# A change to a kernel

A Trainium2 kernel in raw Bass. Each change is traced through the code before it is run; then its result is given, and at the end why.

## The inputs

From the reference program:

~~~python
D_MODEL = 2048
BATCH = 1
SEQ = 256
DEPTH = 2
N_MIXERS = 4
DEEPNORM_ALPHA = (2.0 * DEPTH) ** 0.25
DEEPNORM_BETA = (8.0 * DEPTH) ** -0.25
LN_EPS = 1e-5
D_FF = 4 * D_MODEL
NEG_INF = -1e30
LRU_WIDTH = D_MODEL
LRU_BLOCKS = 8
LRU_BLOCK_W = LRU_WIDTH // LRU_BLOCKS
CONV_WIDTH = 4
LRU_C = 8.0
ATTN_HEAD_DIM = 128
ATTN_HEADS = D_MODEL // ATTN_HEAD_DIM
MOBA_BLOCK = 256
MOBA_TOPK = 3
MOBA_Q_CHUNK = 16
ROPE_THETA = 500000.0
ROPE_DIM = ATTN_HEAD_DIM // 4
RWKV_HEAD_DIM = 64
RWKV_HEADS = D_MODEL // RWKV_HEAD_DIM
RWKV_DECAY_LORA = 96
RWKV_AAA_LORA = 96
RWKV_GATE_LORA = 256
RWKV_LNX_EPS = 64e-5
POOL_WINDOWS = (2, 4, 8, 16)
POOL_GROUPS = len(POOL_WINDOWS)
POOL_GROUP_W = D_MODEL // POOL_GROUPS
kernel_name = "hybrid_rglru_moba_rwkv7_pool_deepnorm"
~~~

The reference program's inputs, by name, type and shape:

~~~text
x: float32 [1, 256, 2048]
ln_g: float32 [2, 2, 2048]
ln_b: float32 [2, 2, 2048]
mlp_w1: float32 [2, 2048, 8192]
mlp_w2: float32 [2, 8192, 2048]
rg_w_in: float32 [1, 2048, 4096]
rg_conv_w: float32 [1, 4, 2048]
rg_conv_b: float32 [1, 2048]
rg_gate_a_w: float32 [1, 8, 256, 256]
rg_gate_a_b: float32 [1, 8, 256]
rg_gate_x_w: float32 [1, 8, 256, 256]
rg_gate_x_b: float32 [1, 8, 256]
rg_lambda: float32 [1, 2048]
rg_w_out: float32 [1, 2048, 2048]
moba_w_qkv: float32 [1, 2048, 6144]
moba_w_out: float32 [1, 2048, 2048]
rwkv_mu: float32 [0, 6, 2048]
rwkv_w_rkv: float32 [0, 3, 2048, 2048]
rwkv_w0: float32 [0, 2048]
rwkv_w_w1: float32 [0, 2048, 96]
rwkv_w_w2: float32 [0, 96, 2048]
rwkv_a0: float32 [0, 2048]
rwkv_a_w1: float32 [0, 2048, 96]
rwkv_a_w2: float32 [0, 96, 2048]
rwkv_g_w1: float32 [0, 2048, 256]
rwkv_g_w2: float32 [0, 256, 2048]
rwkv_k_k: float32 [0, 2048]
rwkv_k_a: float32 [0, 2048]
rwkv_r_k: float32 [0, 32, 64]
rwkv_lnx_g: float32 [0, 2048]
rwkv_lnx_b: float32 [0, 2048]
rwkv_w_out: float32 [0, 2048, 2048]
pool_w: float32 [0, 4, 512, 512]
pool_scale: float32 [0, 2048]
~~~

## The kernel

This version passes the check below. Parts that the changes do not touch are left out, as marked.

~~~python
from contextlib import ExitStack
import numpy as np
import concourse.bass as bass
from concourse import mybir
F32 = mybir.dt.float32
F32R = mybir.dt.float32r
ALU = mybir.AluOpType
ACT = mybir.ActivationFunctionType
AX_X = mybir.AxisListType.X
P = 128
T = 256
D = 2048
NC = D // P
HALVES = T // P
GROUP = 4
NG = NC // GROUP
COLS = GROUP * P
KCH = 2
BLOCKS = NC // KCH
# ... lines 20 to 22 left out
AHEAD = 7
D_FF = 8192
SLABS = D_FF // D
# ... lines 26 to 29 left out
ROPE_HALF = 16
# ... lines 31 to 40 left out
B_QKV = B_MLP0 + 2 * SLABS * NG * BLOCKS
B_MO = B_QKV + 3 * NG * BLOCKS
# ... lines 43 to 47 left out
LATE = AHEAD + BLOCKS - 1
START = AHEAD + 2
NEXT = LATE + 3
# ... lines 51 to 54 left out
MOVES = 16 * GROUP * GROUP
PV_AT = BLOCKS + 1
W2_ORDER = [(t, kb) for lo, hi in ((0, HELD), (HELD, BLOCKS)) for t in range(2) for kb in range(lo, hi)]
W2_DONE = [W2_ORDER.index((t, BLOCKS - 1)) + 1 for t in range(2)]
C_LNG, C_LNB, C_CONVW, C_CONVB, C_BA, C_BX, C_LAM = 0, 64, 128, 192, 208, 224, 240
def build_trunk(nc, x, ln_g, ln_b, mlp_w1, mlp_w2, rg_w_in, rg_conv_w, rg_conv_b, rg_gate_a_w,
                rg_gate_a_b, rg_gate_x_w, rg_gate_x_b, rg_lambda, rg_w_out, moba_w_qkv, moba_w_out,
                rope, out):
    with ExitStack() as ctx:
        def sb(name, shape, dt=F32):
            return ctx.enter_context(nc.sbuf_tensor(name, shape, dt))
        def sem(name):
            return ctx.enter_context(nc.semaphore(name))
        xin = sb("xin", [P, NC, 2, T], F32R)
        hid = sb("hid", [P, NC, 2, T], F32R)
        gate = sb("gate", [P, NC * T])
        f1 = sb("f1", [P, NC * T])
        f2 = sb("f2", [P, NC * T])
        f3 = sb("f3", [P, NC * T])
        wst = sb("wst", [P, STAGE, BLK])
        wh = sb("wh", [P, SPLITS, BLK], F32R)
        wl = sb("wl", [P, SPLITS, BLK], F32R)
        prm = sb("prm", [P, 256])
        ident = sb("ident", [P, P])
# ... lines 79 to 85 stand in the diff
        tok = sb("tok", [P, 3, HALVES])
        stat = sb("stat", [P, 4, 8])
        ps = ctx.enter_context(nc.psum_tensor("ps", [P, 8, 512], F32))
        u3 = f1[:, :].rearrange("p (c t) -> p c t", t=T)
        r3 = f2[:, :].rearrange("p (c t) -> p c t", t=T)
        i3 = f3[:, :].rearrange("p (c t) -> p c t", t=T)
        acc = gate[:, :].rearrange("p (c t) -> p c t", t=T)
# ... lines 93 to 104 stand in the diff
        prob_quad = f2[:, 0:1536].rearrange("p (i n) -> p i n", i=GROUP)
        probt = f2[:, 1536:3072].rearrange("p (h n) -> p h n", n=3 * P)
        res = f1[:, :].rearrange("p (a n) -> p a n", a=HALVES)
        gain_row, bias_row = gate[:, 0:D], gate[:, D:2 * D]
        diag = f2[:, 0:4 * P].rearrange("p (h k n) -> p h k n", h=HALVES, k=2)
        norm_t = f3[:, :].rearrange("p (c t) -> p c t", t=T)
# ... lines 111 to 116 left out
        prm_loaded = sem("prm_loaded")
        wh_done = sem("wh_done")
        wl_done = sem("wl_done")
        mm_done = sem("mm_done")
# ... lines 121 to 159 left out
        ln_inv = sem("ln_inv")
        z_dve = sem("z_dve")
        z_pool = sem("z_pool")
        v_done = sem("v_done")
        x_hi = sem("x_hi")
        h0_ready = sem("h0_ready")
# ... lines 166 to 171 stand in the diff
        bias_ready = sem("bias_ready")
        exp_done = sem("exp_done")
        p_ready = sem("p_ready")
        v_stored = sem("v_stored")
        p_moved = sem("p_moved")
        pt_ready = sem("pt_ready")
# ... lines 178 to 181 left out
        q_ready = sem("q_ready")
        out_shift = sem("out_shift")
        diag_ready = sem("diag_ready")
        out_sum = sem("out_sum")
        out_act = sem("out_act")
        out_done = sem("out_done")
# ... lines 188 to 196 stand in the diff
            return ps[:, 4 + k % 4, :].rearrange("p (c t) -> p c t", t=T)
        def cols_of(w, first):
            return w.rearrange("(b k p) n -> b p k n", k=KCH, p=P)[:, :, :, bass.ds(first, COLS)]
        block = ctx.enter_context(nc.Block())
        @block.sync
        def _(sp):
            def load_block(src, kb, b):
                slot = kb % STAGE
                if b is not None:
                    sp.wait_ge(wl_done, b - (STAGE - 1))
                sp.dma_start(wst[:, slot, :].rearrange("p (k n) -> p k n", k=KCH), src)\
                  .then_inc(stage_full[slot], 16)
            def load_turn(w, col, b, also={}):
                col = sp.snap(col)
                src = cols_of(w, col)
                for kb in range(BLOCKS):
                    if kb in also:
                        also[kb]()
                    load_block(src[kb], kb, b + kb)
            w_in = rg_w_in[0]
            first = cols_of(w_in, D)
            x_src = x[0].rearrange("(a p) n -> p a n", p=P)
            for kb in range(BLOCKS):
                pair = slice(kb * KCH * P, (kb + 1) * KCH * P)
                sp.dma_start(res[:, :, pair], x_src[:, :, pair]).then_inc(x_loaded[kb], 16)
                if kb > 1:
                    load_block(first[kb], kb, None if kb < STAGE else kb)
            for dst, src in ((f2[0:64, 0:P], ln_g.rearrange("a b (c p) -> (a b c) p", p=P)),
                             (f2[64:128, 0:P], ln_b.rearrange("a b (c p) -> (a b c) p", p=P)),
                             (f2[0:64, P:2 * P], rg_conv_w.rearrange("l k (c p) -> (l k c) p", p=P)),
                             (f2[64:80, P:2 * P], rg_conv_b.rearrange("l (c p) -> (l c) p", p=P)),
# ... lines 228 to 234 stand in the diff
            for gb in range(BLOCKS):
                w = (rg_gate_a_w, rg_gate_x_w)[(gb // 2) % 2]
                n0 = (gb // 4) * 4 + (gb % 2) * 2
                sp.wait_ge(wl_done, B_GATES + gb - (STAGE - 1))
                sp.dma_start(wst[:, gb % STAGE, :].rearrange("p (k n) -> p k n", n=LRU_W),
                             w[0, n0:n0 + 2].rearrange("n (k p) v -> p (n k) v", p=P))\
                  .then_inc(stage_full[gb % STAGE], 16)
            with sp.Fori(0, NG) as t:
                load_turn(w_in, t * COLS, B_G + t * BLOCKS)
            load_turn(rg_w_out[0], 0, B_RO)
            sp.wait_ge(h_ready, NG)
            for g in range(NG):
                cols = slice(g * COLS, (g + 1) * COLS)
                sp.dma_start(res[:, :, cols], x_src[:, :, cols]).then_inc(x_again[g], 16)
            with sp.Fori(1, NG) as t:
                load_turn(rg_w_out[0], t * COLS, B_RO + t * BLOCKS)
            def load_rows(n):
                if n == 0:
                    sp.wait_ge(pair_ready, R_RO + BLOCKS)
                else:
                    sp.wait_ge(prepped, NG * (n + 1))
                for dst, src in ((gain_row, ln_g), (bias_row, ln_b)):
                    sp.dma_start(dst, src[n // 2, n % 2:n % 2 + 1, :].to_broadcast([P, D]))\
                      .then_inc(rows_loaded, 16)
            def load_mlp(layer, b0, sq0, free):
                w2 = mlp_w2[layer].rearrange("(s r) n -> s r n", r=D)
                def squares_out(s, t):
                    sp.wait_ge(psum_free, free + s * (2 * NG) + t + 1)
                    for i in range(GROUP):
                        sp.dma_start(to_quad[i], sqr[i * 32:(i + 1) * 32, :, :]).then_inc(sq_out, 16)
                def squares_back(s, t):
                    sp.wait_ge(sq_out, (sq0 + s * NG + t + 1) * (16 * GROUP))
                    sp.dma_start(quad, by_quad.rearrange("p (i n) -> p i n", i=GROUP)).then_inc(sq_back, 16)
                def load_w2(s, t, b):
                    slab = sp.snap(s + 0)
                    col = sp.snap(t * COLS)
                    for kb in range(BLOCKS):
                        src = w2[bass.ds(slab, 1), kb * KCH * P:(kb + 1) * KCH * P, bass.ds(col, COLS)]
                        load_block(src.rearrange("s (k p) n -> p (s k) n", p=P), kb, b + kb)
                def load_w2_pair(s, b, also):
                    slab = sp.snap(s + 0)
                    for n, (t, kb) in enumerate(W2_ORDER):
                        if n in also:
                            also[n]()
                        src = w2[bass.ds(slab, 1), kb * KCH * P:(kb + 1) * KCH * P, t * COLS:(t + 1) * COLS]
                        load_block(src.rearrange("s (k p) n -> p (s k) n", p=P), n, b + n)
                with sp.Fori(0, SLABS) as s:
                    def squares(t):
                        return {2: lambda: squares_out(s, t), 3: lambda: squares_back(s, t)}
                    with sp.Fori(0, 2) as t:
                        load_turn(mlp_w1[layer], s * D + t * COLS, b0 + s * SLAB_BLOCKS + t * BLOCKS)
                    for t in range(2, NG):
                        load_turn(mlp_w1[layer], s * D + t * COLS, b0 + s * SLAB_BLOCKS + t * BLOCKS, squares(t - 2))
                    bw = b0 + NG * BLOCKS + s * SLAB_BLOCKS
                    load_w2_pair(s, bw, {**squares(2), **{BLOCKS + n: f for n, f in squares(3).items()}})
                    with sp.Fori(2, NG) as t:
                        load_w2(s, t, bw + t * BLOCKS)
            load_rows(0)
            load_mlp(0, B_MLP0, 0, T_MLP0)
            def move_qk(g, part):
# ... lines 295 to 301 stand in the diff
                for dst, src in part_moves(prob_quad, prob_out, (0, 1)):
                    sp.dma_start(dst, src).then_inc(p_moved, 16)
            for g in range(NG):
                k_before = {2: lambda: move_qk(g - 1, 1)} if g else {}
                p_before = {3: lambda: move_p(g - 1)} if g else {}
                for part, also in enumerate((k_before, p_before, {2: lambda: move_qk(g, 0)})):
                    load_turn(moba_w_qkv[0], part * D + g * COLS, B_QKV + (3 * g + part) * BLOCKS, also)
# ... lines 309 to 315 left out
            with sp.Fori(2, NG) as t:
                load_turn(moba_w_out[0], t * COLS, B_MO + t * BLOCKS)
            load_mlp(1, B_MLP1, SLABS * NG, T_MLP1)
            for h in range(HALVES):
                for g in range(1, NG):
                    sp.wait_ge(out_done, h * (NG - 1) + g)
                    cols = slice(g * COLS, (g + 1) * COLS)
                    sp.dma_start(out[0, h * P:(h + 1) * P, cols], res[:, h, cols]).then_inc(stored, 16)
            sp.wait_ge(stored, 16 * HALVES * NG)
        @block.gpsimd
        def _(pool):
# ... lines 327 to 332 left out
            for lo, base, n in ((0, 0, P), (P, P, 2 * P)):
                pool.affine_select(out=maskt[:, lo:lo + n], in_=maskt[:, lo:lo + n],
                                   compare_op=ALU.is_ge, fill=NEG, base=base,
                                   pattern=[[-1, n]], channel_multiplier=1).then_inc(consts, 1)
            for n in range(3):
                for g in (2, 3):
                    cols = slice(g * COLS, (g + 1) * COLS)
                    pool.wait_ge(ln_inv, 2 * n + 1)
                    pool.tensor_scalar(res[:, 0, cols], res[:, 0, cols], mv[:, 0, 0:1], rstd[:, 0:1],
                                       ALU.subtract, ALU.mult).then_inc(z_pool, 1)
        @block.tensor
        def _(pe):
            one_by_one = [(n, low) for n in range(GROUP) for low in range(2)]
            by_twos = [(n, low) for m in range(0, GROUP, 2) for low in range(2) for n in (m, m + 1)]
            def turn(src, half, b, ready, between={}, halved=False):
                dst = banks(half)
                for kb in range(BLOCKS):
# ... lines 350 to 356 left out
                    for c in range(kb * KCH, (kb + 1) * KCH):
# ... lines 358 to 360 left out
                        for n, low in (by_twos if kb == 0 else one_by_one):
                            w = slice(c % KCH * COLS + n * P, c % KCH * COLS + (n + 1) * P)
                            if low:
                                mm = pe.matmul(dst[:, n, 0:T], wl[:, s, w], src[:, c, 0, :],
                                               start=False, stop=(c == NC - 1))
                            else:
                                pe.matmul(dst[:, n, :], wh[:, s, w], src[:, c, :, :], start=(c == 0), stop=False)
                    mm.then_inc(mm_done, 1)
            def token_step(src, first, a, c, part, low, at=None):
                s = (c // KCH if at is None else at) % SPLITS
                w = slice(c % KCH * COLS, (c % KCH + 1) * COLS)
                dst = ps[:, first + a, :]
# ... lines 373 to 375 left out
            def token_turn(src, first, b, ready, between={}):
                for kb in range(BLOCKS):
# ... lines 378 to 385 left out
                    mm.then_inc(mm_done, 1)
            def last_token_turn(b, ready, n):
                for a in range(HALVES):
                    for kb in range(BLOCKS):
# ... lines 390 to 395 left out
                        if a == 1:
                            mm.then_inc(mm_done, 1)
# ... lines 398 to 415 left out
            def parameters():
                pe.wait_ge(prm_loaded, 16 * 8)
# ... lines 418 to 434 left out
            for gt in range(4):
                dst = banks(gt % 2)
# ... lines 437 to 440 left out
                for half in range(2):
                    gb = 2 * gt + half
                    pe.wait_ge(pair_ready, R_CONV + 4 * (gt // 2) + 2 * half + 2)
# ... lines 444 to 457 left out
                    mm.then_inc(mm_done, 1)
# ... lines 459 to 497 left out
            def begun_token_turn(n, b, ready):
                for kb in range(BLOCKS):
# ... lines 500 to 508 left out
                    mm.then_inc(mm_done, 1)
            def scores(g):
                S = banks(1)
                pe.wait_ge(qk_ready, 2 * g + 2)
# ... lines 513 to 518 left out
            def weighted(g):
                pe.wait_ge(pt_ready, g + 1)
# ... lines 521 to 527 left out
            def output_sums(free):
# ... lines 529 to 531 left out
                for h in range(HALVES):
                    pe.matmul(ps[:, h, :], ident[:, :], bias_row[:, 0:COLS], start=True, stop=False)
                for h in range(HALVES):
                    pe.wait_ge(diag_ready, 2 * h + 2)
                    pe.matmul(ps[:, h, :], diag[:, h, 0, :], res[:, h, 0:COLS], start=False, stop=False)
                    pe.matmul(ps[:, h, :], diag[:, h, 1, :], gain_row[:, 0:COLS], start=False, stop=True)\
# ... lines 538 to 547 left out
            def held_pair(src, b, ready, free, between={}):
                for n, (t, kb) in enumerate(W2_ORDER):
# ... lines 550 to 555 left out
                    for c in range(kb * KCH, (kb + 1) * KCH):
                        for part, low in ((0, 0), (1, 0), (0, 1)):
                            for a in range(HALVES):
                                mm = token_step(src, 4 * t, a, c, part, low, n)
                    mm.then_inc(mm_done, 1)
# ... lines 561 to 592 left out
            out_unit(B_RO, R_RO, T_RO, 0)
            mlp(B_MLP0, R_LN0, R_SQ0, T_MLP0, 1)
            for g in range(NG):
                b = B_QKV + 3 * g * BLOCKS
                own, other = 2 * (g % 2), 2 * (1 - g % 2)
                if g == 0:
                    begun_token_turn(1, b, R_LN1)
                else:
                    pe.wait_ge(qk_evict, HALVES * 2 * g)
                    token_turn(xin, own, b, R_LN1)
                    pe.wait_ge(v_stored, g)
                token_turn(xin, other, b + BLOCKS, R_LN1, {1: lambda: weighted(g - 1)} if g else {})
                pe.wait_ge(qk_evict, HALVES * (2 * g + 1))
                token_turn(xin, own, b + 2 * BLOCKS, R_LN1, {BLOCKS - 1: lambda: scores(g)})
            out_unit(B_MO, R_ATT, T_MO, 2)
            mlp(B_MLP1, R_LN2, R_SQ1, T_MLP1, 3)
        @block.scalar
        def _(act):
            def split_hi(b, turn_no, off):
                slot = off % STAGE
                act.wait_ge(stage_full[slot], turn_no * (16 * BLOCKS // STAGE) + 16 * (off // STAGE + 1))
                if not (isinstance(b, int) and b + off < SPLITS):
                    act.wait_ge(mm_done, b + (off - (SPLITS - 1)))
                act.activation(wh[:, off % SPLITS, :], wst[:, slot, :], ACT.Copy).then_inc(wh_done, 1)
            def splits(b, turn_no, lo=AHEAD, hi=AHEAD + BLOCKS):
                for off in range(lo, hi):
                    split_hi(b, turn_no, off)
            def take_hl(half, b, dst, done):
                act.wait_ge(mm_done, b + BLOCKS)
                act.activation(dst, banks(half)[:, :, T:2 * T], ACT.Copy).then_inc(done, 1)
            first = cols_of(rg_w_in[0], D)
            for q, landed in enumerate((first_half, stage_full[0])):
                act.dma_start(wst[:, 0, q * COLS:(q + 1) * COLS], first[0, :, q, :]).then_inc(landed, 16)
            act.dma_start(wst[:, 1, :].rearrange("p (k n) -> p k n", k=KCH), first[1]).then_inc(stage_full[1], 16)
# ... lines 627 to 638 left out
            def conv_hi_part(g):
                act.wait_ge(conv_link, (g + 1) * (CONV - 1))
                rows = slice(g * GROUP, (g + 1) * GROUP)
                act.activation(hid[:, rows, 0, :], acc[:, rows, :], ACT.Copy).then_inc(conv_hi, 1)
            def conv_start(g):
                act.wait_ge(psum_free, T_U + g + 1)
                for c in range(g * GROUP, (g + 1) * GROUP):
                    tap = C_CONVW + (CONV - 1) * NC + c
                    ins = act.activation(acc[:, c, :], u3[:, c, :], ACT.Identity,
                                         scale=prm[:, tap:tap + 1], bias=prm[:, C_CONVB + c:C_CONVB + c + 1])
                ins.then_inc(conv_begun, 1)
            for t in range(NG):
# ... lines 651 to 659 left out
                splits(b, t, AHEAD + CONV if t else BLOCKS, LATE)
                take_hl(t % 2, b, u3[:, t * GROUP:(t + 1) * GROUP, :], hl_copied)
                splits(b, t, LATE)
            conv_start(NG - 1)
            for gt in range(4):
                splits(B_GATES, B_GATES // BLOCKS, AHEAD + 2 * gt, AHEAD + 2 * gt + 1)
                act.wait_ge(mm_done, B_GATES + 2 * gt + 2)
                dst, bias = ((r3, C_BA), (i3, C_BX))[gt % 2]
                for o in range(8):
                    c = (gt // 2) * 8 + o
                    sg = act.activation(dst[:, c, :], banks(gt % 2)[:, o // 2, (o % 2) * T:(o % 2 + 1) * T],
# ... lines 671 to 713 left out
            def norm_value(n, h, g):
                bank = 6 + g % 2 if h == 0 else 4 + g
                act.wait_ge(xt_done, STEPS * (n + 1) + h * NG + g + 1)
                for q in range(GROUP):
                    c = g * GROUP + q
                    gain, bias = C_LNG + n * NC + c, C_LNB + n * NC + c
                    ins = act.activation(norm_t[:, c, h * P:(h + 1) * P], ps[:, bank, q * P:(q + 1) * P], ACT.Identity,
                                         scale=prm[:, gain:gain + 1], bias=prm[:, bias:bias + 1])
                ins.then_inc(v_done, 1)
# ... lines 723 to 727 left out
            def last_pair(b, no, n):
                splits(b, no, START, NEXT - 1)
                b, no = b + BLOCKS, no + 1
                if n == 2:
                    act.wait_ge(prepped, NG * (n + 1))
                    for dst, src in ((gain_row, ln_g), (bias_row, ln_b)):
                        act.dma_start(dst, src[1, 0:1, :].to_broadcast([P, D])).then_inc(rows_loaded, 16)
# ... lines 735 to 745 left out
                if n == 3:
                    output_half(1)
                    for h in range(HALVES):
                        act.wait_ge(out_sum, h + 1)
                        act.activation(res[:, h, 0:COLS], ps[:, h, :], ACT.Copy).then_inc(out_act, 1)
# ... lines 751 to 758 left out
            def out_unit(b0, n):
                if n == 0:
                    act.activation(tok[:, 1, 0:1], eps[:, 0:1], ACT.Sqrt)
                    splits(b0, b0 // BLOCKS, START, NEXT)
                else:
                    splits(b0, b0 // BLOCKS, START, LATE + 2)
                    weighted_hi(NG - 1)
                    act.activation(tok[:, 1, 0:1], eps[:, 0:1], ACT.Sqrt)
                    splits(b0, b0 // BLOCKS, LATE + 2, NEXT)
                splits(b0 + BLOCKS, b0 // BLOCKS + 1, START, NEXT)
                last_pair(b0 + 2 * BLOCKS, b0 // BLOCKS + 2, n)
            def mlp(b0, sq, n):
# ... lines 771 to 773 left out
                def w1_turns(s):
                    for t in range(NG):
                        b, no = b0 + s * SLAB_BLOCKS + t * BLOCKS, b0 // BLOCKS + s * (2 * NG) + t
                        splits(b, no, START, START + 1)
                        if t:
                            squares_hi(s, t - 1)
                        splits(b, no, START + 1, LATE)
                        act.wait_ge(mm_done, b + BLOCKS)
                        if t:
                            act.wait_ge(sq_turned, sq + s * NG + t)
                        for a in range(HALVES):
                            by_part = sqr.rearrange("p q (c a r) -> p a c q r", c=GROUP, a=HALVES)[:, a]
                            by_col = banks(t % 2)[:, a, :].rearrange("p (c q r) -> p c q r", c=GROUP, q=GROUP)
                            act.activation(by_part, by_col, ACT.Relu).then_inc(sq_relu, 1)
                        splits(b, no, LATE, NEXT)
                def w2_turns(s, last):
                    for t in range(last):
                        b, no = b0 + NG * BLOCKS + s * SLAB_BLOCKS + t * BLOCKS, b0 // BLOCKS + NG + s * (2 * NG) + t
                        splits(b, no, START, START + 1)
                        if t == 0:
                            squares_hi(s, NG - 1)
                        splits(b, no, START + 1, NEXT)
# ... lines 796 to 799 left out
                if n == 3:
                    act.wait_ge(prepped, NG * (n + 1))
                    for dst, src in ((gain_row, ln_g), (bias_row, ln_b)):
                        act.dma_start(dst, src[1, 1:2, :].to_broadcast([P, D])).then_inc(rows_loaded, 16)
# ... lines 804 to 808 left out
            mlp(B_MLP0, 0, 1)
            def take_qk(g, part, first):
                act.wait_ge(mm_done, B_QKV + (3 * g + part + 1) * BLOCKS)
                if part == 0 and g:
                    act.wait_ge(pt_ready, g)
                if part:
                    act.wait_ge(qk_moved, MOVES * (2 * g + 1))
                for a in range(HALVES):
                    by_part = qk_out.rearrange("p q (c a r) -> p a c q r", c=GROUP, a=HALVES)[:, a]
                    by_col = ps[:, first + a, :].rearrange("p (c q r) -> p c q r", c=GROUP, q=GROUP)
                    act.activation(by_part, by_col, ACT.Copy).then_inc(qk_evict, 1)
# ... lines 820 to 826 stand in the diff
                for h in range(GROUP):
                    for a, cols in enumerate((slice(0, P), slice(P, 3 * P))):
                        ex = act.activation(prob[:, h, cols], prob[:, h, cols], ACT.Exp, scale=QK_SCALE,
                                            bias=stat[:, h, 2 + a:3 + a], accum_out=stat[:, h, 4 + a:5 + a])
                ex.then_inc(exp_done, 1)
            def move_p(g):
                act.wait_ge(p_ready, g + 1)
                for dst, src in part_moves(prob_quad, prob_out, (2, 3)):
                    act.dma_start(dst, src).then_inc(p_moved, 16)
            def weighted_hi(g):
                act.wait_ge(pv_done, g + 1)
                act.activation(hid[:, g * GROUP:(g + 1) * GROUP, 0, :],
                               ps[:, 6:8, :].rearrange("p b (c t) -> p (b c) t", t=T), ACT.Copy).then_inc(pv_hi, 1)
            for g in range(NG):
                b, no = B_QKV + 3 * g * BLOCKS, B_QKV // BLOCKS + 3 * g
                own, other = 2 * (g % 2), 2 * (1 - g % 2)
                splits(b, no, START, LATE + 1)
                take_qk(g, 0, own)
                splits(b, no, LATE + 1, NEXT)
                b, no = b + BLOCKS, no + 1
                splits(b, no, START, START + 1)
                if g:
                    weighted_hi(g - 1)
                splits(b, no, START + 1, LATE + 1)
                take_qk(g, 1, other)
                splits(b, no, LATE + 1, NEXT)
                b, no = b + BLOCKS, no + 1
                splits(b, no, START, LATE + 1)
                act.wait_ge(mm_done, b + BLOCKS)
                act.activation(vg, ps[:, own:own + 2, :], ACT.Copy).then_inc(v_stored, 1)
                exponentials(g)
                splits(b, no, LATE + 1, NEXT)
# ... lines 859 to 862 left out
        def _(dve):
            def split_lo(b, off):
                dve.wait_ge(wh_done, b + (off + 1))
                if not (isinstance(b, int) and b + off < SPLITS):
                    dve.wait_ge(mm_done, b + (off - (SPLITS - 1)))
                dve.tensor_tensor(wl[:, off % SPLITS, :], wst[:, off % STAGE, :], wh[:, off % SPLITS, :],
                                  ALU.subtract).then_inc(wl_done, 1)
            def splits(b, lo=AHEAD, hi=AHEAD + BLOCKS):
                for off in range(lo, hi):
                    split_lo(b, off)
            def add_hh(half, dst, copied, n):
                dve.wait_ge(copied, n)
                return dve.tensor_tensor(dst, dst, banks(half)[:, :, 0:T], ALU.add)
            for k in range(BLOCKS):
                rows = slice(k * KCH, (k + 1) * KCH)
# ... lines 878 to 880 left out
                if k == 0:
                    for q, (copied, done) in enumerate(((first_hi, first_lo), (wh_done, wl_done))):
                        half = slice(q * COLS, (q + 1) * COLS)
                        dve.wait_ge(copied, 1)
                        dve.tensor_tensor(wl[:, 0, half], wst[:, 0, half], wh[:, 0, half], ALU.subtract)\
# ... lines 886 to 888 left out
            links = [0]
            def link(ins):
                links[0] += 1
                ins.then_inc(sp_link, 1)
                dve.wait_ge(sp_link, links[0])
            lam = prm[:, C_LAM:C_LAM + NC]
            absl, y, den, s, z, p, neg8, pos4 = (small[:, k, :] for k in range(8))
            def softplus_abs():
                dve.wait_ge(prm_t, 1)
                dve.tensor_copy(prm[:, :], ps[:, 4, 0:256]).then_inc(prm_ready, 1)
# ... lines 899 to 908 left out
            def softplus_series():
# ... lines 910 to 916 left out
                dve.tensor_scalar(pos4, p, LRU_C / 2, None, ALU.mult).then_inc(sp_ready, 1)
            def conv_step(g, k):
# ... lines 919 to 922 left out
                for q in range(GROUP):
                    c = g * GROUP + q
                    col = C_CONVW + (CONV - 1 - k) * NC + c
                    ins = dve.scalar_tensor_tensor(out=acc[:, c, k:T], in0=u3[:, c, 0:T - k],
                                                   scalar=prm[:, col:col + 1], in1=acc[:, c, k:T],
                                                   op0=ALU.mult, op1=ALU.add)
                ins.then_inc(conv_link, 1)
# ... lines 930 to 956 left out
            def gated_input(g):
                rows = slice(g * GROUP, (g + 1) * GROUP)
                dve.wait_ge(sig_done, 2 * (g // 2) + 2)
                dve.tensor_tensor(i3[:, rows, :], i3[:, rows, :], acc[:, rows, :], ALU.mult).then_inc(ui_ready, 1)
            def root(g):
                rows = slice(g * GROUP, (g + 1) * GROUP)
                dve.wait_ge(rec_root, g + 1)
                dve.scalar_tensor_tensor(out=r3[:, rows, :], in0=u3[:, rows, :], scalar=1.0,
                                         in1=r3[:, rows, :], op0=ALU.add, op1=ALU.mult).then_inc(rec_link, 1)
                dve.wait_ge(ui_ready, g + 1)
                dve.wait_ge(rec_link, g + 1)
                dve.tensor_tensor(i3[:, rows, :], i3[:, rows, :], r3[:, rows, :], ALU.mult).then_inc(b_ready, 1)
            def states(g):
                dve.wait_ge(b_ready, g + 1)
                for c in range(g * GROUP, (g + 1) * GROUP):
                    ins = dve.tensor_tensor_scan(out=r3[:, c, :], data0=u3[:, c, :], data1=i3[:, c, :],
                                                 initial=0.0, op0=ALU.mult, op1=ALU.add)
                ins.then_inc(h_ready, 1)
# ... lines 975 to 1006 left out
            def prepare(n, g):
# ... lines 1008 to 1011 left out
                else:
                    dve.wait_ge(rows_loaded, 32 * (n + 1))
                    dve.wait_ge(xt_done, STEPS * (n + 2))
                    dve.scalar_tensor_tensor(
                        out=res[:, :, cols_for(g)], in0=res[:, :, cols_for(g)], scalar=ALPHA,
                        in1=gain_row[:, cols_for(g)].unsqueeze(1).to_broadcast([P, HALVES, COLS]),
                        op0=ALU.mult, op1=ALU.mult).then_inc(res_link, 1)
                    dve.wait_ge(res_link, NG * n + g + 1)
                    dve.scalar_tensor_tensor(
                        out=res[:, :, cols_for(g)],
                        in0=bias_row[:, cols_for(g)].unsqueeze(1).to_broadcast([P, HALVES, COLS]), scalar=ALPHA,
                        in1=res[:, :, cols_for(g)], op0=ALU.mult, op1=ALU.add).then_inc(prepped, 1)
            def add_turn(half, b, cols):
                dve.wait_ge(mm_done, b + BLOCKS)
# ... lines 1026 to 1031 left out
            def last_turn(b, free, n):
                g = NG - 1
                def add_half(h):
                    if h == 0:
                        dve.wait_ge(ln_half, n + 1)
                    else:
                        dve.wait_ge(mm_done, b + BLOCKS)
                    ins = dve.tensor_tensor(res[:, h, cols_for(g)], res[:, h, cols_for(g)], ps[:, 4 + h, :], ALU.add)
                    if h == 0:
                        ins.then_inc(ln_added, 1)
                        dve.wait_ge(ln_added, n + 1)
                    else:
                        ins.then_inc(psum_free, 1)
# ... lines 1045 to 1052 left out
                def z(h, g):
                    dve.tensor_scalar(res[:, h, cols_for(g)], res[:, h, cols_for(g)], mv[:, h, 0:1], rstd[:, h:h + 1],
                                      ALU.subtract, ALU.mult).then_inc(z_dve, 1)
# ... lines 1056 to 1068 left out
                def finish(h):
                    for g in range(1, NG):
                        dve.scalar_tensor_tensor(out=res[:, h, cols_for(g)], in0=res[:, h, cols_for(g)],
                                                 scalar=mv[:, h, 0:1], in1=gain_row[:, cols_for(g)],
                                                 op0=ALU.subtract, op1=ALU.mult).then_inc(out_link, 1)
# ... lines 1074 to 1078 left out
                    for g in range(1, NG):
                        dve.wait_ge(out_link, (NG - 1) * h + g)
                        dve.scalar_tensor_tensor(out=res[:, h, cols_for(g)], in0=res[:, h, cols_for(g)],
                                                 scalar=rstd[:, h:h + 1], in1=bias_row[:, cols_for(g)],
                                                 op0=ALU.mult, op1=ALU.add).then_inc(out_done, 1)
# ... lines 1084 to 1111 left out
            def softmax_end(g):
# ... lines 1113 to 1115 left out
                by_part = prob_out.rearrange("p q (h k r) -> p k h q r", k=3, r=32)
                for k in range(3):
                    a = min(k, 1)
                    ins = dve.tensor_tensor(by_part[:, k],
# ... lines 1120 to 1122 left out
                ins.then_inc(p_ready, 1)
            def turn_p(g):
                dve.wait_ge(p_moved, MOVES * (g + 1))
                dve.transpose(f2[:, 1536:3072].rearrange("p (b i t) -> p i b t", i=GROUP, t=32),
                              prob_quad.rearrange("p i (b r) -> p i b r", r=32)).then_inc(pt_ready, 1)
# ... lines 1128 to 1165 left out
            def mlp(b0, sq, free, n):
# ... lines 1167 to 1170 left out
                def squares_lo(s, t):
                    rows = slice(t * GROUP, (t + 1) * GROUP)
# ... lines 1173 to 1175 left out
                def with_squares(s, t, b):
                    turn_squares(s, t)
                    splits(b, START, START + 1)
                    squares_lo(s, t)
                    splits(b, START + 1, LATE)
                def w1_turns(s):
                    for t in range(NG):
# ... lines 1183 to 1185 left out
                        else:
                            splits(b, START, LATE)
                        dve.wait_ge(sq_relu, (sq + s * NG + t + 1) * HALVES)
                        dve.tensor_tensor(sqr, sqr, sqr, ALU.mult).then_inc(psum_free, 1)
                        splits(b, LATE, NEXT)
                def w2_turn(s, t, b):
                    held = (W2_DONE[0] - BLOCKS, W2_DONE[1] - 2 * BLOCKS)
                    if t == 0:
                        with_squares(s, NG - 1, b)
                        splits(b, LATE, LATE + held[0])
                    elif t == 1:
                        splits(b, LATE + held[0] - BLOCKS, LATE)
                    else:
                        splits(b, START, LATE)
                def add_w2(s, t, b):
                    add_turn(t % 2, b + (W2_DONE[t] - (t + 1) * BLOCKS if t < 2 else 0), cols_for(t))
                    if t:
                        splits(b, LATE, NEXT)
# ... lines 1204 to 1218 left out
                for t in range(NG):
# ... lines 1220 to 1227 left out
                    else:
                        add_turn(t % 2, b, cols_for(t))
                        splits(b, LATE, NEXT - 1)
                    statistics(t, turns + 1)
                    if n == 3 and t == 0:
                        dve.wait_ge(rows_loaded, 32 * 4)
                        dve.wait_ge(ln_stat, 8 * n + HALVES)
                        dve.tensor_tensor(res[:, :, cols_for(0)], res[:, :, cols_for(0)],
                                          gain_row[:, cols_for(0)].unsqueeze(1).to_broadcast([P, HALVES, COLS]),
# ... lines 1237 to 1278 stand in the diff
                                  maskt[:, :].unsqueeze(1).to_broadcast([P, GROUP, 3 * P]), ALU.add)\
                   .then_inc(att_link, 1)
                dve.wait_ge(att_link, 3 * g + 1)
                dve.tensor_reduce(stat[:, :, 0:1], prob[:, :, 0:P], AX_X, ALU.max)
                dve.tensor_reduce(stat[:, :, 1:2], prob[:, :, P:3 * P], AX_X, ALU.max)\
                   .then_inc(att_link, 1)
                dve.wait_ge(att_link, 3 * g + 2)
                dve.tensor_scalar(stat[:, :, 2:4], stat[:, :, 0:2], -QK_SCALE, None, ALU.mult)\
                   .then_inc(bias_ready, 1)
                splits(b, START + 4, LATE + 1)
                softmax_end(g)
                splits(b, LATE + 1, NEXT)
            out_unit(B_MO, T_MO, 2)
            mlp(B_MLP1, SLABS * NG, T_MLP1, 3)
_INS = ["x", "ln_g", "ln_b", "mlp_w1", "mlp_w2", "rg_w_in", "rg_conv_w", "rg_conv_b", "rg_gate_a_w",
        "rg_gate_a_b", "rg_gate_x_w", "rg_gate_x_b", "rg_lambda", "rg_w_out", "moba_w_qkv", "moba_w_out"]
def rope_table():
# ... lines 1296 to 1302 stand in the diff
    nc = _bacc.Bacc("TRN2", target_bir_lowering=False, num_devices=1, dynamic_dma_scratch_size=8192)
    arrays, args = {}, []
    given = {n: inputs[n] for n in _INS}
    given["rope"] = rope_table()
    for name, value in given.items():
        a = np.ascontiguousarray(value)
# ... lines 1309 to 1311 left out
    out = nc.dram_tensor("out_dram", (1, T, D), F32, kind="ExternalOutput").ap()
# ... lines 1313 to 1315 left out
~~~

## The check

Each version is built for the chip and then run in the instruction-level simulator with its race detector on. The run must end, and the outputs must be finite and agree with the reference within bounds. A version can fail by a data race, a semaphore race, a deadlock, NaN or inf, wrong values, a read of memory that it has not written, or a refusal by the build. The simulator fills memory that was never written with NaN and refuses most reads of bytes that still belong to an earlier tile. The race detector takes semaphore waits and drains, with what follows from them, as order. Queue order serves between TensorE's matmuls and transposes, except in the row-tile case below; on another engine it does not order a compute instruction's write after an earlier compute instruction's read, whatever the distance. It also counts as data races, when nothing orders them, two engines on one PSUM bank and 32-partition quadrant, reads included; two matmuls from different row tiles of one tiling mode into one bank and quadrant; and two Pool instructions in which different Q7 cores both read or both write the same 16 partitions, the cores being counted from each operand's start partition. A wait on an engine's compute instruction covers its earlier compute instructions. Most reads of SBUF or PSUM bytes last written under another tensor's name are refused, padding included.

## Change 1, to the kernel above

~~~diff
--- before.py
+++ after.py
@@ -79,7 +79,7 @@
         eps = sb("eps", [P, 1])
         ones = sb("ones", [P, P])
         maskt = sb("maskt", [P, 3 * P])
-        ropet = sb("ropet", [32, 2, T])
+        ropet = sb("ropet", [P, HALVES, 2, 32])
         small = sb("small", [P, 8, NC])
         bnst = sb("bnst", [P, HALVES, NG, 6])
         mv = sb("mv", [P, HALVES, 2])
@@ -93,12 +93,12 @@
         qg = f3[:, 0:1024].rearrange("p (c t) -> p c t", t=T)
         kg = f3[:, 1024:2048].rearrange("p (c t) -> p c t", t=T)
         vg = f3[:, 2048:3072].rearrange("p (a n) -> p a n", a=HALVES)
-        rot = f3[:, 3072:4096].rearrange("p (c t) -> p c t", t=T)
         sqr = f2[:, 0:1024].rearrange("p (q n) -> p q n", q=GROUP)
         quad = f2[:, 1024:2048].rearrange("p (i n) -> p i n", i=GROUP)
         sq_t = f2[:, 2048:3072].rearrange("p (c t) -> p c t", t=T)
-        cosd = f2[:, 3072:4096].rearrange("p (c t) -> p c t", t=T)
+        cosd, rot = (f2[:, k:k + 256].rearrange("p (c a r) -> p c a r", a=HALVES, r=32) for k in (3072, 3328))
         qk_out = f2[:, 0:1024].rearrange("p (q n) -> p q n", q=GROUP)
+        turned = qk_out[:, 0, :].rearrange("p (c a r) -> p c a r", a=HALVES, r=32)
         qk_quad = f3[:, 3072:4096].rearrange("p (i n) -> p i n", i=GROUP)
         prob = f2[:, 0:1536].rearrange("p (h n) -> p h n", n=3 * P)
         prob_out = f2[:, 1536:3072].rearrange("p (q n) -> p q n", q=GROUP)
@@ -166,6 +166,7 @@
         qk_evict = sem("qk_evict")
         qk_moved = sem("qk_moved")
         qk_link = sem("qk_link")
+        qk_rotated = sem("qk_rotated")
         qk_ready = sem("qk_ready")
         scores_done = sem("scores_done")
         att_link = sem("att_link")
@@ -188,9 +189,8 @@
         stored = sem("stored")
         by_quad = nc.dram_tensor("sq_by_quad", (P, HALVES * COLS), F32, kind="Internal").ap()
         to_quad = by_quad.rearrange("(q t) (i n) -> i t q n", q=GROUP, i=GROUP)
-        def part_moves(dst, src, of):
-            return [(dst[q * 32:(q + 1) * 32, i, :], src[i * 32:(i + 1) * 32, q, :])
-                    for i in of for q in range(GROUP)]
+        def part_moves(dst, src, of, to=range(GROUP)):
+            return [(dst[q * 32:(q + 1) * 32, i, :], src[i * 32:(i + 1) * 32, q, :]) for q in to for i in of]
         def banks(half):
             return ps[:, 4 * half:4 * half + 4, :]
         def xt_bank(k):
@@ -228,7 +228,7 @@
                              (f2[80:96, P:2 * P], rg_gate_a_b.rearrange("l n (c p) -> (l n c) p", p=P)),
                              (f2[96:112, P:2 * P], rg_gate_x_b.rearrange("l n (c p) -> (l n c) p", p=P)),
                              (f2[112:128, P:2 * P], rg_lambda.rearrange("l (c p) -> (l c) p", p=P)),
-                             (ropet[:, :, :], rope)):
+                             (ropet[:, :, :, :], rope.rearrange("(a p) s r -> p a s r", p=P))):
                 sp.dma_start(dst, src).then_inc(prm_loaded, 16)
             with sp.Fori(1, NG) as t:
                 load_turn(w_in, D + t * COLS, B_U + t * BLOCKS)
@@ -295,7 +295,10 @@
                 sp.wait_ge(qk_evict, HALVES * (2 * g + part + 1))
                 if 2 * g + part:
                     sp.wait_ge(qk_ready, 2 * g + part)
-                for dst, src in part_moves(qk_quad, qk_out, (0, 1)):
+                for dst, src in part_moves(qk_quad, qk_out, (0, 1), range(1, GROUP)):
+                    sp.dma_start(dst, src).then_inc(qk_moved, 16)
+                sp.wait_ge(qk_rotated, 2 * g + part + 1)
+                for dst, src in part_moves(qk_quad, qk_out, (0, 1), (0,)):
                     sp.dma_start(dst, src).then_inc(qk_moved, 16)
             def move_p(g):
                 sp.wait_ge(p_ready, g + 1)
@@ -820,7 +823,10 @@
                 act.wait_ge(qk_evict, HALVES * (2 * g + part + 1))
                 if 2 * g + part:
                     act.wait_ge(qk_ready, 2 * g + part)
-                for dst, src in part_moves(qk_quad, qk_out, (2, 3)):
+                for dst, src in part_moves(qk_quad, qk_out, (2, 3), range(1, GROUP)):
+                    act.dma_start(dst, src).then_inc(qk_moved, 16)
+                act.wait_ge(qk_rotated, 2 * g + part + 1)
+                for dst, src in part_moves(qk_quad, qk_out, (2, 3), (0,)):
                     act.dma_start(dst, src).then_inc(qk_moved, 16)
             def exponentials(g):
                 act.wait_ge(bias_ready, g + 1)
@@ -1237,42 +1243,44 @@
                                           ALU.mult).then_inc(q_ready, 1)
             out_unit(B_RO, T_RO, 0)
             mlp(B_MLP0, 0, T_MLP0, 1)
-            cos_t = ropet[:, 0:1, :].to_broadcast([32, GROUP, T])
-            sin_t = ropet[:, 1:2, :].to_broadcast([32, GROUP, T])
-            swap = [k ^ ROPE_HALF for k in range(32)]
+            cos_t, sin_t = (ropet[:, :, k, :].unsqueeze(1).to_broadcast([P, GROUP, HALVES, 32]) for k in range(2))
             dve.wait_ge(consts, 6)
-            def rotate(g, part, dst):
-                links = 3 * (2 * g + part)
+            dve.wait_ge(prm_loaded, 16 * 8)
+            def rotate(g, part):
+                n = 2 * g + part
+                dve.wait_ge(qk_evict, HALVES * (n + 1))
+                if n:
+                    dve.wait_ge(qk_rotated, n)
+                dve.tensor_tensor(cosd, turned, cos_t, ALU.mult)
+                for lo, other in ((0, ROPE_HALF), (ROPE_HALF, 0)):
+                    half, swapped = slice(lo, lo + ROPE_HALF), slice(other, other + ROPE_HALF)
+                    ins = dve.tensor_tensor(rot[:, :, :, half], turned[:, :, :, swapped], sin_t[:, :, :, half],
+                                            ALU.mult)
+                ins.then_inc(qk_link, 1)
+                dve.wait_ge(qk_link, n + 1)
+                dve.tensor_tensor(turned, cosd, rot, ALU.add).then_inc(qk_rotated, 1)
+            def turn_qk(g, part, dst):
                 dve.wait_ge(qk_moved, MOVES * (2 * g + part + 1))
                 dve.transpose(dst.rearrange("p c (a i t) -> p i (c a) t", a=HALVES, t=32),
-                              qk_quad.rearrange("p i (b r) -> p i b r", r=32)).then_inc(qk_link, 1)
-                dve.wait_ge(qk_link, links + 1)
-                dve.tensor_tensor(cosd[0:32, :, :], dst[0:32, :, :], cos_t, ALU.mult)
-                dve.stream_shuffle(rot[0:32, :, :], dst[0:32, :, :], swap).then_inc(qk_link, 1)
-                dve.wait_ge(qk_link, links + 2)
-                dve.tensor_tensor(rot[0:32, :, :], rot[0:32, :, :], sin_t, ALU.mult).then_inc(qk_link, 1)
-            def rotated(g, part, dst):
-                dve.wait_ge(qk_link, 3 * (2 * g + part) + 3)
-                dve.tensor_tensor(dst[0:32, :, :], cosd[0:32, :, :], rot[0:32, :, :], ALU.add).then_inc(qk_ready, 1)
+                              qk_quad.rearrange("p i (b r) -> p i b r", r=32)).then_inc(qk_ready, 1)
             for g in range(NG):
                 b = B_QKV + 3 * g * BLOCKS
+                splits(b, START, START + 2)
                 if g:
-                    splits(b, START, START + 2)
                     turn_p(g - 1)
-                    splits(b, START + 2, NEXT)
-                else:
-                    splits(b, START, NEXT)
+                splits(b, START + 2, LATE + 1)
+                rotate(g, 0)
+                splits(b, LATE + 1, NEXT)
                 b += BLOCKS
                 splits(b, START, START + 2)
                 if g:
                     weighted_lo(g - 1)
-                rotate(g, 0, qg)
-                splits(b, START + 2, START + 3)
-                rotated(g, 0, qg)
-                splits(b, START + 3, NEXT)
+                turn_qk(g, 0, qg)
+                splits(b, START + 2, LATE + 1)
+                rotate(g, 1)
+                splits(b, LATE + 1, NEXT)
                 b += BLOCKS
-                rotate(g, 1, kg)
-                rotated(g, 1, kg)
+                turn_qk(g, 1, kg)
                 splits(b, START, START + 4)
                 dve.wait_ge(scores_done, g + 1)
                 dve.tensor_tensor(prob, banks(1)[:, :, 0:3 * P],
@@ -1296,7 +1304,7 @@
     inv = np.float32(500000.0) ** (-np.arange(0, 32, 2, dtype=np.float32) / np.float32(32))
     ang = np.arange(T, dtype=np.float32)[None, :] * inv.astype(np.float32)[:, None]
     cos, sin = np.cos(ang).astype(np.float32), np.sin(ang).astype(np.float32)
-    return np.stack([np.concatenate([cos, cos]), np.concatenate([-sin, sin])], axis=1)
+    return np.stack([np.concatenate([cos, cos]), np.concatenate([-sin, sin])], axis=1).T
 def kernel(**inputs):
     import concourse.bacc as _bacc
     from concourse.bass_utils import run_bass_kernel_spmd as _run
~~~

### Trace

1. The diff, hunk by hunk.
   - `ropet` goes from `[32, 2, T]` to `[P, HALVES, 2, 32]`, so 2048 bytes per partition become 512.
   - `cosd` and `rot` become f2[3072:3328] and f2[3328:3584]; `turned` names `qk_out[:, 0, :]`; `rot` leaves f3.
   - Semaphore `qk_rotated` is added.
   - `part_moves` gains `to` and iterates q outermost.
   - The rope DMA source is rearranged.
   - SP and ACT moves: targets q = 1..3 go first, then a wait on `qk_rotated`, then q = 0.
   - DVE: `rotate` works before the moves, `turn_qk` only transposes, and the loop is reordered.
   - The rope table is transposed.

2. Layout. ACT evicts `ps[:, first + a, :]`, tokens on partitions, into `qk_out` viewed as p, q, (c a r). With r = 32, c = 4, a = 2, each q holds 256 columns. `turned` is q = 0, f2[0:256], the first 32 dims of each of four heads, which matches `ROPE_HALF` = 16.
   Does the table agree? The stack is [32, 2, 256]; `.T` gives [256, 2, 32]. `rearrange("(a p) s r -> p a s r")` puts token a*128 + p at partition p, half a. For r in 0..15, `rot` gets turned[16..31] * (-sin); for r in 16..31, turned[0..15] * (+sin). Adding turned * cos gives the old formula, so the values agree.

3. Operands. `cos_t` is [P, 4, 2, 32] with steps 0, 64, 1: three free dims. `softmax_end` already writes a `tensor_tensor` output `by_part[:, k]` of p, h, q, r, also with three free dims that do not merge. The half slices are [P, 4, 2, 16] on both inputs and the output. Every operand is fp32 in SBUF starting at partition 0, so the different-quadrant condition that the Trainium skill warns of for two SBUF inputs is absent. The rope DMA has runs of 64 floats and takes its partitions from dim 0 on the SBUF side. All legal.

4. Writers before first reads. `ropet` is written by the eighth DMA on `prm_loaded`; DVE adds `dve.wait_ge(prm_loaded, 16 * 8)` before the loop. All eight must land for 128, so the table is present. `cosd` is written in full by the first product; `rot` by the two half products, columns 0..15 and 16..31. `turned` is covered by `dve.wait_ge(qk_evict, HALVES * (n + 1))`: n = 0 needs 2, n = 7 needs 16, two increments per `take_qk`.

5. DVE's own hazards. DVE queue order gives no safety between a write and a following read, as the Trainium skill says for same-engine read-after-write. The last product increments `qk_link`; `wait_ge(qk_link, n + 1)` covers it and the two earlier instructions, so the add sees `cosd` and `rot`, and its overwrite of `turned` follows the three reads. At n = 1, can the first product overwrite `cosd` while the add of n = 0 still reads? `wait_ge(qk_rotated, 1)` closes that; n = 7 waits 7 likewise.

6. DMA against the add. The early moves have q in 1..3 and read `src[..., q, :]`, columns 256..1023; the add writes columns 0..255, which are disjoint. The q = 0 moves wait `qk_rotated` >= 2g + part + 1, incremented by the add itself. Counts: SP issues 3*2 + 2 = 8, ACT 8, so 16 DMAs * 16 = 256 = `MOVES`. Could increments of n + 1 fill n's count? n + 1's moves wait `qk_evict` of n + 1 and `qk_ready` >= n + 1, and the latter comes from the transpose that already waited for n's full count. No foreign increments can meet the wait.

7. Buffer reuse. `qk_out` for K is written by ACT after `qk_moved` >= 256*(2g + 1), and those moves follow the add. For the next Q, ACT waits `pt_ready` >= g, from `turn_p(g - 1)`, which on DVE follows `turn_qk(g - 1, 1)` and its wait for 256*2g; `turn_p` is also the reader of `prob_quad`, which overlaps `turned`. `prob` (f2[0:1536]) is written by DVE after `turn_qk(g, 1)` waited for every K move. `qk_quad` is rewritten after `qk_ready` >= n, now the transpose's own increment. `qg` and `kg` are rewritten only after DVE waited `scores_done` of the previous g. `cosd` and `rot` begin at 3072, past `prob_out` and `probt`, which end at 3072, and the printed attention code puts nothing else there.

8. Deadlock, ACT against DVE. The printed ACT moves follow the eviction inside `take_qk`, so ACT now stops there until DVE rotates. Before `take_qk(g, 0, own)` ACT has run `splits(b, no, START, LATE + 1)`, offsets 9..14; DVE before `rotate(g, 0)` needs `wh_done` only for offsets up to 14. Both ranges end at LATE = 14. `rotate` then needs only `qk_evict`, incremented before ACT stops. For K: ACT reaches `take_qk(g, 1)` after offset 14 of part 1, DVE the same. Between them DVE waits in `weighted_lo` and `turn_qk(g, 0)`, both fed by ACT work already issued and by SP. No cycle here.

9. Deadlock, SP. `move_qk(g, 0)` stands at kb = 2 of part 2's loads, so blocks through base2 + 1 are loaded before SP waits for `qk_rotated` 2g + 1. `rotate(g, 0)` needs splits through part 0's offset 14, base1 + 6: loaded. DVE's part 1 offset 10 is base2 + 2, loaded after that move, but `rotate(g, 0)` stands earlier on DVE, so SP gets released.
   `move_qk(g, 1)` stands at kb = 2 of the next part 0, with blocks through base2 + 9 loaded. `rotate(g, 1)` needs offset 14 of part 1, base2 + 6, and offsets 15 and 16 before `turn_qk(g, 1)` are base2 + 7 and base2 + 8: loaded. The move for g = 3 lies in lines left out, unchanged.

10. PE progress. The third turn waits `qk_evict` >= 2*(2g + 1), met before ACT stops. `scores(g)` waits `qk_ready` 2g + 2 before the last block of part 2; that needs `turn_qk(g, 1)`, whose preceding offset 16 is base2 + 8. Its `mm_done` need lies early in part 2 on any SPLITS near `AHEAD` + 1; SPLITS itself is left out. `weighted(g - 1)` needs `turn_p(g - 1)`, placed before offset 11 of part 0, so it comes early enough.

11. Weighing. No fault was found in values, counts, order or operands. The riskiest new access is the add overwriting `turned` in `qk_out` while other moves read that buffer; the column split at 256 and the wait on `qk_rotated` before the q = 0 moves close it. The next risk is ACT's new stop in `take_qk`, closed by both engines splitting up to `LATE + 1` first. The forecast is that the version passes.

Verdict before the run: it passes the check (chance of passing: 88 in 100).

### Result

The version passed the check. It also gave the right result on a Trainium2 chip.

## Why change 1 passed

A near version failed with a data race:

~~~text
PsumBankConflict: PSUM bank conflict (core 0): DVE READ(ps) and the earlier Activation READ(ps) both use PSUM bank 0, partitions 0-31, and nothing orders them: the earlier instruction is Activation instruction #611 and engine DVE is only synchronized with Activation instructions through #610.
Prior Instruction I-11676 : ACT Activation wait:S[mm_done]>=368 out=[dt.float32@f2_set+256:[[4096, 128], [64, 4], [256, 3], [1, 32]]] in=[dt.float32@ps_set+32:[[4096, 128], [128, 4], [1, 96]], 0, 1, 0] func=ActivationFunctionType.Copy  update:S[qk_evict]++1
[cut]
~~~

From that version to this one (the hunks that bear on the fault; 5 others are left out):

~~~diff
--- before.py
+++ after.py
@@ -97,6 +97,7 @@
         quad = f2[:, 1024:2048].rearrange("p (i n) -> p i n", i=GROUP)
         sq_t = f2[:, 2048:3072].rearrange("p (c t) -> p c t", t=T)
-        cosd, rot = (f2[:, k:k + 256].rearrange("p (a c r) -> p a c r", a=HALVES, r=32) for k in (3072, 3328))
+        cosd, rot = (f2[:, k:k + 256].rearrange("p (c a r) -> p c a r", a=HALVES, r=32) for k in (3072, 3328))
         qk_out = f2[:, 0:1024].rearrange("p (q n) -> p q n", q=GROUP)
+        turned = qk_out[:, 0, :].rearrange("p (c a r) -> p c a r", a=HALVES, r=32)
         qk_quad = f3[:, 3072:4096].rearrange("p (i n) -> p i n", i=GROUP)
         prob = f2[:, 0:1536].rearrange("p (h n) -> p h n", n=3 * P)
@@ -818,12 +818,14 @@
                     act.wait_ge(qk_moved, MOVES * (2 * g + 1))
                 for a in range(HALVES):
-                    by_part = qk_out.rearrange("p q (c a r) -> p a c q r", c=GROUP, a=HALVES)[:, a, :, 1:GROUP]
-                    by_col = ps[:, first + a, :].rearrange("p (c q r) -> p c q r", c=GROUP, q=GROUP)[:, :, 1:GROUP]
+                    by_part = qk_out.rearrange("p q (c a r) -> p a c q r", c=GROUP, a=HALVES)[:, a]
+                    by_col = ps[:, first + a, :].rearrange("p (c q r) -> p c q r", c=GROUP, q=GROUP)
                     act.activation(by_part, by_col, ACT.Copy).then_inc(qk_evict, 1)
                 act.wait_ge(qk_evict, HALVES * (2 * g + part + 1))
-                act.wait_ge(qk_rotated, 2 * g + part + 1)
                 if 2 * g + part:
                     act.wait_ge(qk_ready, 2 * g + part)
-                for dst, src in part_moves(qk_quad, qk_out, (2, 3)):
+                for dst, src in part_moves(qk_quad, qk_out, (2, 3), range(1, GROUP)):
+                    act.dma_start(dst, src).then_inc(qk_moved, 16)
+                act.wait_ge(qk_rotated, 2 * g + part + 1)
+                for dst, src in part_moves(qk_quad, qk_out, (2, 3), (0,)):
                     act.dma_start(dst, src).then_inc(qk_moved, 16)
             def exponentials(g):
@@ -1242,25 +1244,20 @@
             out_unit(B_RO, T_RO, 0)
             mlp(B_MLP0, 0, T_MLP0, 1)
-            cos_t, sin_t = (ropet[:, :, k, :].unsqueeze(2).to_broadcast([P, HALVES, GROUP, 32]) for k in range(2))
+            cos_t, sin_t = (ropet[:, :, k, :].unsqueeze(1).to_broadcast([P, GROUP, HALVES, 32]) for k in range(2))
             dve.wait_ge(consts, 6)
             dve.wait_ge(prm_loaded, 16 * 8)
-            def rotate(g, part, first):
+            def rotate(g, part):
                 n = 2 * g + part
-                dve.wait_ge(mm_done, B_QKV + (3 * g + part + 1) * BLOCKS)
+                dve.wait_ge(qk_evict, HALVES * (n + 1))
                 if n:
                     dve.wait_ge(qk_rotated, n)
-                x = ps[:, first:first + 2, :].rearrange("p a (c n) -> p a c n", n=P)
-                dve.tensor_tensor(cosd, x[:, :, :, 0:32], cos_t, ALU.mult)
+                dve.tensor_tensor(cosd, turned, cos_t, ALU.mult)
                 for lo, other in ((0, ROPE_HALF), (ROPE_HALF, 0)):
                     half, swapped = slice(lo, lo + ROPE_HALF), slice(other, other + ROPE_HALF)
-                    ins = dve.tensor_tensor(rot[:, :, :, half], x[:, :, :, swapped], sin_t[:, :, :, half], ALU.mult)
+                    ins = dve.tensor_tensor(rot[:, :, :, half], turned[:, :, :, swapped], sin_t[:, :, :, half],
+                                            ALU.mult)
                 ins.then_inc(qk_link, 1)
                 dve.wait_ge(qk_link, n + 1)
-                if part == 0 and g:
-                    dve.wait_ge(pt_ready, g)
-                if part:
-                    dve.wait_ge(qk_moved, MOVES * (2 * g + 1))
-                dve.tensor_tensor(qk_out[:, 0, :].rearrange("p (c a r) -> p a c r", a=HALVES, r=32), cosd, rot,
-                                  ALU.add).then_inc(qk_rotated, 1)
+                dve.tensor_tensor(turned, cosd, rot, ALU.add).then_inc(qk_rotated, 1)
             def turn_qk(g, part, dst):
                 dve.wait_ge(qk_moved, MOVES * (2 * g + part + 1))
~~~

The place most likely to break is the moment Q or K leaves PSUM, when both ACT and DVE want it.

Here only ACT reads `ps`: it copies all four parts with `act.activation(by_part, by_col, ACT.Copy).then_inc(qk_evict, 1)`. DVE's `rotate` starts with `dve.wait_ge(qk_evict, HALVES * (n + 1))` and takes its inputs from `turned`, which is SBUF. Both half copies are therefore complete before DVE reads, and no PSUM bank is shared.

The near version gave ACT only parts `1:GROUP` and let DVE read the rest through `x = ps[:, first:first + 2, :]`. For the first Q (g = 0, part 0) both engines waited only on `mm_done` for these reads, so they could read together. The message names that pair: a DVE read and ACT instruction #611 (I-11676), with DVE synchronized only through #610, both on bank 0, partitions 0-31. Different columns do not help.

The deciding rule is in the check and the message: two engines on one bank and quadrant conflict, reads included. The Trainium skill's PSUM page agrees, having measured ScalarE reads against VectorE reads on trn2.

The later in-place add is held by `dve.wait_ge(qk_link, n + 1)`. The q = 0 moves are held by their wait on `qk_rotated`.

The trace in hindsight. The forecast was right. Step 4 decided it, with `dve.wait_ge(qk_evict, HALVES * (n + 1))`; step 5 orders the in-place add, and step 6 orders the moves after it. The recount agrees: 16 moves of 16 make 256, LATE is 14, and n = 7 needs 16 evictions.

The trace did not state that `rotate` reads the evicted copy and so shares no PSUM bank with ACT, although step 2 places `turned` in f2 and step 4 names the wait on the eviction. Step 10 rested on the left-out SPLITS value, and step 9 set aside the g = 3 move, whose lines are left out. The pass settles both doubts for this build, along with the deadlock questions of steps 8 to 10. The chip result was also right.

To carry over. When a change lets a second engine work on data that another engine is evicting from PSUM, check whether it reads the bank itself or the evicted SBUF copy, and whether its wait is on the eviction or only on the matmul; two reads of one bank and quadrant already conflict.
